# A change to a kernel

A Trainium2 kernel in raw Bass. Each change is traced through the code before it is run; then its result is given, and at the end why.

## The inputs

From the reference program:

~~~python
D_MODEL = 1024
BATCH = 1
SEQ = 128
DEPTH = 2
DEC_BATCH = 1
DEC_SEQ = 512
PAST_LEN = 128
GRID_W = 64
MIX_W = D_MODEL
N_HEADS = 4
QK_DIM = 64
V_DIM = 2 * QK_DIM
ATTN_W = N_HEADS * V_DIM
F_GROUPS = 4
F_CH = (MIX_W - ATTN_W) // F_GROUPS
FOURIER_W = F_GROUPS * F_CH
QK_W = N_HEADS * 2 * QK_DIM
IN_W = 2 * QK_W + ATTN_W + FOURIER_W
ROPE_THETA = 10000.0
Q_BLOCK = 128
D_FF = 2816
N_EXPERTS = 8
TOP_K = 2
D_FF_E = 1024
N_DENSE = (DEPTH + 1) // 2
N_MOE = DEPTH // 2
N_MOD = 6
EPS = 1e-6
kernel_name = "hybrid_diffattn_fnet_prefix_dit_step"
_drawn_inputs = setup_inputs
def setup_inputs(seed: int = 0) -> dict:
    key = jax.random.key(seed)
    ks = jax.random.split(key, 24)
    D = D_MODEL
    def nrm(k, shape, s):
        return jax.random.normal(k, shape, jnp.float32) * s
    return {
        "x_prompt": nrm(ks[0], (BATCH, SEQ, D), 1.0),
        "x_sample": nrm(ks[1], (DEC_BATCH, DEC_SEQ, D), 1.0),
        "cache_k": nrm(ks[2], (DEC_BATCH, DEPTH, PAST_LEN, N_HEADS, 2, QK_DIM), 1.0),
        "cache_v": nrm(ks[3], (DEC_BATCH, DEPTH, PAST_LEN, N_HEADS, V_DIM), 1.0),
        "c": nrm(ks[4], (DEC_BATCH, D), 1.0),
        "c_ctx": nrm(ks[5], (D,), 1.0),
        "g_attn_pre": 1.0 + nrm(ks[6], (DEPTH, D), 0.05),
        "g_attn_post": 1.0 + nrm(ks[7], (DEPTH, D), 0.05),
        "g_ffn_pre": 1.0 + nrm(ks[8], (DEPTH, D), 0.05),
        "g_ffn_post": 1.0 + nrm(ks[9], (DEPTH, D), 0.05),
        "w_ada": nrm(ks[10], (DEPTH, D, N_MOD * D), 0.5 * D ** -0.5),
        "b_ada": nrm(ks[11], (DEPTH, N_MOD * D), 0.01),
        "w_in": nrm(ks[12], (DEPTH, D, IN_W), D ** -0.5),
        "lam_params": nrm(ks[13], (DEPTH, 4, QK_DIM), 0.1),
        "g_subln": 1.0 + nrm(ks[14], (DEPTH, V_DIM), 0.05),
        "w_fnet": nrm(ks[15], (DEPTH, F_GROUPS, F_CH, F_CH), F_CH ** -0.5),
        "w_out": nrm(ks[16], (DEPTH, MIX_W, D), MIX_W ** -0.5),
        "w_gate": nrm(ks[17], (N_DENSE, D, D_FF), D ** -0.5),
        "w_up": nrm(ks[18], (N_DENSE, D, D_FF), D ** -0.5),
        "w_down": nrm(ks[19], (N_DENSE, D_FF, D), D_FF ** -0.5),
        "w_router": nrm(ks[20], (N_MOE, D, N_EXPERTS), D ** -0.5),
        "e_gate": nrm(ks[21], (N_MOE, N_EXPERTS, D, D_FF_E), D ** -0.5),
        "e_up": nrm(ks[22], (N_MOE, N_EXPERTS, D, D_FF_E), D ** -0.5),
        "e_down": nrm(ks[23], (N_MOE, N_EXPERTS, D_FF_E, D), D_FF_E ** -0.5),
    }
def setup_inputs(seed=0):
    import zlib
    import numpy as np
    out = dict(_drawn_inputs(seed))
    spreads = {}
    factors = {}
    for name, (base, spread) in spreads.items():
        noise = np.random.default_rng([zlib.crc32(name.encode()), seed]).standard_normal(out[name].shape)
        drawn = base * np.exp(spread * noise) if base else spread * noise
        out[name] = __import__('jax').numpy.asarray(drawn.astype(out[name].dtype))
    for name, factor in factors.items():
        out[name] = (out[name] * factor).astype(out[name].dtype)
    return out
~~~

## The kernel

This version passes the check below. Parts that the changes do not touch are left out, as marked.

~~~python
import itertools
import math
from contextlib import ExitStack
import numpy as np
import concourse.bass as bass
from concourse import mybir
from concourse.alu_op_type import AluOpType as ALU
F32 = mybir.dt.float32
F32R = mybir.dt.float32r
U32 = mybir.dt.uint32
I32 = mybir.dt.int32
ACT = mybir.ActivationFunctionType
AX = mybir.AxisListType
D = 1024
KC = D // 128
L = 2
T_LAT, T_CTX, PAST = 512, 128, 128
T = T_LAT + T_CTX
NT = T // 128
H, QK, V = 4, 64, 128
# ... lines 21 to 37 left out
SCALE = QK ** -0.5
HALF = T // 2
BANK = 512
# ... lines 41 to 76 left out
        self.total = [0] * 8
# ... lines 78 to 89 left out
        before, k = self.total[b], self.per.get(b, 0) if self.i is not None else 0
# ... lines 91 to 93 left out
def build(nc, dram, out):
# ... lines 95 to 101 left out
    with ExitStack() as ctx:
        def sem(name):
            return ctx.enter_context(nc.semaphore(name))
# ... lines 105 to 107 left out
        def sb(name, shape, dt=F32):
            off = top[0]
            top[0] += (int(np.prod(shape[1:])) * 4 + 31) // 32 * 32
            return at(name, shape, dt, off)
# ... lines 112 to 121 left out
        o_all = at("o_all", [128, NT, H * V], F32, act_off + half_kc)
        probs = at("probs", [128, 2, 2, T], F32, act_off + 3 * half_kc)
        o_norm = at("o_norm", [128, NT, H * V], F32, act_off + 2 * half_kc)
# ... lines 125 to 132 left out
        qT = at("qT", [128, H, T], F32, m_off + 10240)
        kT = at("kT", [128, H, T + PAST], F32, m_off + 20480)
        vt = at("vt", [128, NT + 1, H * V], F32, m_off + 32768)
        rope_t = at("rope_t", [128, T_LAT], F32, m_off + 45056)
        aT = at("aT", [128, 2, T], F32, m_off + 45056)
        q_low = at("q_low", [128, H, T], F32R, m_off + 10240)
        k_low = at("k_low", [128, H, T + PAST], F32R, m_off + 20480)
# ... lines 140 to 165 left out
        c_high = at("c_high", [128, H, PAST], F32R, gate_off + 6144)
        NCONST = 4 * 128 + 2 * T_LAT + 8 + SLOTS + 128 + NT + 2 + 2
        const_off = top[0]
        consts = sb("consts", [128, NCONST])
        ident, rot, c128, s128 = (consts[:, 128 * i:128 * (i + 1)] for i in range(4))
        cos_r, sin_r = consts[:, 512:512 + T_LAT], consts[:, 512 + T_LAT:512 + 2 * T_LAT]
        iota8 = consts[:, 512 + 2 * T_LAT:512 + 2 * T_LAT + 8]
        iota_s = consts[:, 520 + 2 * T_LAT:520 + 2 * T_LAT + SLOTS]
        tri = consts[:, 520 + 2 * T_LAT + SLOTS:520 + 2 * T_LAT + SLOTS + 128]
# ... lines 175 to 185 left out
        ssq = sb("ssq", [128, L * 40])
        msq = sb("msq", [128, L * 40])
        rstd = sb("rstd", [128, L * 40])
        part = sb("part", [128, L, NT])
        mhalf = sb("mhalf", [128, 20])
        lamt = sb("lamt", [64, L, 4])
        lam2 = sb("lam2", [64, L, 2])
# ... lines 193 to 199 stand in the diff
        sfar = sb("sfar", [128, NT * H])
        o_junk = at("o_junk", [128, V], F32, act_off + 8192)
        gcol = sb("gcol", [128, KC, 2])
        w_rt = sb("w_rt", [128, KC, E])
        rt_h = sb("rt_h", [128, KC, E], F32R)
        rt_l = sb("rt_l", [128, KC, E], F32R)
        cond = at("cond", [128, KC, 32], F32, top[0])
# ... lines 207 to 219 left out
        both = sb("both", [128, NT, E])
# ... lines 221 to 226 left out
        total = sb("total", [128, E])
# ... lines 228 to 240 left out
        hn_d = nc.dram_tensor("hn_d", (T + SLOTS, D), F32, kind="Internal").ap()
        sum_d = nc.dram_tensor("sum_d", (T + SLOTS, D), F32, kind="Internal").ap()
        list_d = nc.dram_tensor("list_d", (128 * COLS_T, 2), F32, kind="Internal").ap()
        assert top[0] <= nc.sbuf_usable_end, top[0]
        ps = ctx.enter_context(nc.psum_tensor("ps", [128, 8 * BANK], F32))
        def bank(b, lo, hi):
            return ps[:, b * BANK + lo:b * BANK + hi]
        def pair(b):
            return ps[:, b * BANK:(b + 2) * BANK].rearrange("p (a n) -> p a n", a=2)[:, :, 0:HALF]
        def wide_bank(b):
            return ps[:, b * BANK:b * BANK + T]
        def w_slot(n):
            return split_no[n] % RING
        def qk_high(l):
            n = w_slot(unit_no["in", l, 5])
            return tuple(w[n][:, :].rearrange("p (h n) -> p h n", h=H) for w in (wh, wl))
        def gate_up(b, up):
            return ps[:, b * BANK:(b + 2) * BANK].rearrange("p (a n) -> p a n", a=2)[:, :, up * COLS:(up + 1) * COLS]
        raw_landed = [sem(f"raw_landed{s}") for s in range(RING)]
        wh_ready, wl_ready = sem("wh_ready"), sem("wl_ready")
        sums_used = sem("sums_used")
        bank_full = [sem(f"bank_full{b}") for b in range(8)]
        bank_free = [sem(f"bank_free{b}") for b in range(8)]
# ... lines 264 to 276 left out
        nmax_ready, a_ready = sem("nmax_ready"), sem("a_ready")
# ... lines 278 to 309 left out
        def in_time(mx, g):
            return mx[:, 4 + g, 0:T_LAT].rearrange("p (n a) -> p a n", a=2)
        def named(p):
            return p if isinstance(p, int) else "more"
        fills = Fills()
        block = ctx.enter_context(nc.Block())
        @block.tensor
        def _(pe):
            mm = nc.tensor.matmul
            def fill(key, b):
                before = fills.next(key, b)
                if not (isinstance(before, int) and before == 0):
                    pe.wait_ge(bank_free[b], before)
            def all_read():
                for b in range(8):
                    if fills.total[b]:
                        pe.wait_ge(bank_free[b], fills.total[b])
# ... lines 327 to 335 left out
            def ada(n, b=7):
# ... lines 337 to 344 left out
                last.then_inc(bank_full[b], 1)
            def ada_turn(n, b=7):
# ... lines 347 to 353 left out
                last.then_inc(bank_full[b], 1)
            def turn_norm(l, kind, product):
                all_read()
                m = 2 * l + (kind == "pre_f")
                def turn(c):
                    b = 4 + 2 * (c % 2)
                    fill(("turn", m, c), b)
                    for t in range(NT):
                        if c == 0:
                            pe.wait_ge(z_ready, NT * m + t + 1)
                        last = nc.tensor.transpose(bank(b, t * 128, (t + 1) * 128), z[:, t, c * 128:(c + 1) * 128], ident)
                    last.then_inc(bank_full[b], 1)
# ... lines 366 to 372 left out
                pe.wait_ge(bank_free[4], fills.total[4])
                pe.wait_ge(bank_free[6], fills.total[6])
            def first_products(n, keys):
                def product(k):
                    if k == 0:
                        pe.wait_ge(wl_ready, split_no[n] + 1)
                        fill(keys[0], 0)
                        fill(keys[1], 2)
                    for j, b in ((0, 0), (1, 2)):
# ... lines 382 to 384 left out
                        if k == KC - 1:
                            last.then_inc(bank_full[b], 1)
                return product
            def router_products(k):
                if k == 0:
                    fill(("router",), 0)
                for w, xp in ((rt_h, hn_h), (rt_l, hn_h), (rt_h, hn_l)):
                    for j in range(2):
                        last = mm(bank(j, 0, HALF)[0:E], w[:, k, :], xp[:, k, j * HALF:(j + 1) * HALF],
                                  start=(k == 0 and w is rt_h and xp is hn_h), stop=(k == KC - 1 and xp is hn_l))
                if k == KC - 1:
                    last.then_inc(bank_full[0], 1)
            def proj_in(l):
                for u in range(1, 6):
                    n = unit_no["in", l, u]
                    pe.wait_ge(wl_ready, split_no[n] + 1)
                    for j in range(2):
                        c = 2 * u + j
                        b = 2 * (c % 4)
                        fill(("in", l, c), b)
                        three([bank(b, 0, HALF), bank(b + 1, 0, HALF)],
                              lambda w, k, j=j: w[:, k * COLS + j * 128:k * COLS + j * 128 + 128],
                              [(0, HALF), (HALF, T)], w_slot(n), range(KC)).then_inc(bank_full[b], 1)
                all_read()
                for c in range(2 * H):
                    pe.wait_ge(q_out if c % 2 == 0 else k_out, H * l + c // 2 + 1)
                    fill(("rot", l, c), c)
                    mm(bank(c, 0, T_LAT), rot, (qT if c % 2 == 0 else kT)[:, c // 2, 0:T_LAT],
                       start=True, stop=True).then_inc(bank_full[c], 1)
                for u in range(6, 8):
                    n = unit_no["in", l, u]
                    pe.wait_ge(wl_ready, split_no[n] + 1)
                    for t in range(NT):
                        b = (5 * (u - 6) + t) % 8
                        fill(("val", l, u - 6, t), b)
                        for k in range(KC):
                            for i, (xp, w) in enumerate(((hn_h, wh), (hn_h, wl), (hn_l, wh))):
                                last = mm(bank(b, 0, COLS), xp[:, k, t * 128:(t + 1) * 128],
                                          w[w_slot(n)][:, k * COLS:(k + 1) * COLS],
                                          start=(k == 0 and i == 0), stop=(k == KC - 1 and i == 2))
                        last.then_inc(bank_full[b], 1)
                all_read()
            def attention(l):
                pe.wait_ge(v_out, 2 * NT * (l + 1))
                pe.wait_ge(cache_landed, 32 * (l + 1))
                steps = [(h, t) for h in range(H) for t in range(NT)]
                def scores(s):
                    h, t = steps[s]
                    pe.wait_ge(rope_ready, 2 * H * l + 2 * h + 2)
# ... lines 434 to 442 stand in the diff
                        keys = ((c_high, k_low, c_high), (kh, k_low, kh))[1 - cached]
                        n_k = PAST if cached else T_LAT
# ... lines 445 to 456 stand in the diff
                    pe.wait_ge(a_ready, no + 1)
                    fill(("aT", l, s), 4)
                    for i in range(tiles):
                        last = nc.tensor.transpose(bank(4, i * 128, (i + 1) * 128), probs[:, s % 2, 0, i * 128:(i + 1) * 128], ident)
                    last.then_inc(bank_full[4], 1)
                def values(s):
                    h, t = steps[s]
                    tiles = [0, 1, 2, 3, 5] if t < 4 else [4]
                    pe.wait_ge(bank_free[4], fills.named["aT", l, s][1])
                    fill(("o", l, s), 6)
                    for i, kt in enumerate(tiles):
# ... lines 468 to 482 stand in the diff
                    pe.wait_ge(params_landed, 96)
                for i, m in enumerate((c128, s128)):
                    b = (0, 7)[i]
                    fill(("m12", l, i), b)
                    mm(bank(b, 0, 512), m, w_fn[:, :], start=True, stop=True).then_inc(bank_full[b], 1)
            def fourier(l):
                pe.wait_ge(m12_ready, 2 * (l + 1))
                pe.wait_ge(fold_ready, 2 * (l + 1))
                for g2 in range(2):
                    for t in range(NT):
                        b = 2 + (NT * g2 + t) % 6
                        fill(("z", l, t, g2), b)
                        for g in (2 * g2, 2 * g2 + 1):
                            src = fT[:, g, T_LAT:T] if t == 4 else fold[:, g, t // 2, t % 2 * 128:(t % 2 + 1) * 128]
                            last = mm(bank(b, 256 * (g % 2), 256 * (g % 2) + 256), src,
                                      m12[:, g, :, :].rearrange("p a e -> p (a e)"), start=True, stop=True)
                        last.then_inc(bank_full[b], 1)
                n = unit_no["dft", l, 0]
                pe.wait_ge(wl_ready, split_no[n] + 1)
                for g in range(G):
                    pe.wait_ge(zl_ready, 2 * NT * l + NT * (g // 2) + 4)
                    fill(("mf", l, g), g)
                    for odd in range(2):
                        for t in range(2):
                            for i in range(2):
                                for j, (zz, w) in enumerate(((z_h, wh), (z_h, wl), (z_l, wh))):
                                    col = ((2 * t + i) * 2 + odd) * 256
                                    last = mm(bank(g, odd * 256, (odd + 1) * 256), zz[:, 2 * odd + t, g, i * 128:(i + 1) * 128],
                                              w[w_slot(n)][:, col:col + 256],
                                              start=(t == 0 and i == 0 and j == 0), stop=(t == 1 and i == 1 and j == 2))
                    last.then_inc(bank_full[g], 1)
# ... lines 514 to 516 left out
                fill(("mfc", l), 4)
                for g in range(G):
                    for i in range(2):
                        for j, (zz, w) in enumerate(((z_h, dft_h), (z_h, dft_l), (z_l, dft_h))):
                            last = mm(bank(4, g * 128, (g + 1) * 128), zz[:, 4, g, i * 128:(i + 1) * 128],
                                      w[:, i * 128:(i + 1) * 128], start=(i == 0 and j == 0), stop=(i == 1 and j == 2))
                last.then_inc(bank_full[4], 1)
                pe.wait_ge(o_ready, H * NT * (l + 1))
                for h in range(H):
                    b = (6, 0, 2, 4)[h]
                    pe.wait_ge(bank_free[b + 1], fills.total[b + 1])
                    fill(("sub", l, h), b)
                    for t in range(NT):
                        last = nc.tensor.transpose(bank(b, t * 128, (t + 1) * 128), o_norm[:, t, h * V:(h + 1) * V], ident)
                    last.then_inc(bank_full[b], 1)
            def gate_rows(g):
                pe.wait_ge(gcol_ready, g + 1)
                for cond in range(2):
                    for hf in range(2):
                        b = 4 + 2 * cond + hf
                        fill(("gate_bc", g, cond, hf), b)
                        for c in range(4):
                            last = mm(bank(b, c * 128, (c + 1) * 128), gcol[:, 4 * hf + c, cond:cond + 1].broadcast_to([128, 128]),
                                      ident, start=True, stop=True)
                        last.then_inc(bank_full[b], 1)
            def proj_out(l):
                pe.wait_ge(mf_ready, 2 * G * (l + 1))
                for hf in range(2):
                    for kh in range(2):
# ... lines 546 to 549 left out
                        for t in range(NT):
# ... lines 551 to 559 left out
                            if kh == 1:
                                last.then_inc(bank_full[b], 1)
                            elif t == NT - 1:
                                last.then_inc(sums_used, 1)
            def hidden(l, blk):
                for name in ("gate", "up"):
# ... lines 566 to 569 left out
                    for j in range(2):
                        b = 2 * j
                        fill((name, blk, j), b)
                        three([bank(b, 0, HALF), bank(b + 1, 0, HALF)],
                              lambda w, kk, j=j: w[:, kk * COLS + j * 128:kk * COLS + j * 128 + 128],
                              [(0, HALF), (HALF, T)], w_slot(n), range(KC)).then_inc(bank_full[b], 1)
            def down(l, blk):
# ... lines 577 to 579 left out
                for t in range(NT):
                    for hf in range(2):
# ... lines 582 to 589 left out
                        last.then_inc(bank_full[b], 1)
# ... lines 591 to 598 left out
            def turn_rows(key, to, j, b):
# ... lines 600 to 604 left out
                last.then_inc(bank_full[b], 1)
            def first_list():
# ... lines 607 to 611 left out
                last.then_inc(bank_full[3], 1)
            def experts():
                def turn_back(t):
# ... lines 615 to 619 left out
                    last.then_inc(bank_full[b], 1)
# ... lines 621 to 624 left out
                last.then_inc(bank_full[0], 1)
# ... lines 626 to 634 left out
                mm(bank(0, NT * E, (NT + 1) * E), ones[:, :], tsel[:, :], start=True, stop=True).then_inc(bank_full[0], 1)
# ... lines 636 to 640 left out
                def turn_hidden(p, h, q, tiles):
# ... lines 642 to 648 left out
                    last.then_inc(bank_full[b], 1)
                def turn(p, h, tiles, more=True):
                    for j, (kind, q) in enumerate(EXP_UNITS):
                        w_h, w_l = wh[(S_STATIC + j) % RING], wl[(S_STATIC + j) % RING]
                        pe.wait_ge(wl_ready, S_STATIC + j + 1 + h * N_EU + p * (2 * N_EU))
                        if kind != "down":
# ... lines 655 to 658 left out
                            for st in range(tiles):
# ... lines 660 to 667 left out
                                if half:
                                    last.then_inc(bank_full[b + st], 1)
                            if not half:
                                last.then_inc(lower_used, 1)
                            elif tiles == 1:
                                pe.nop().then_inc(bank_full[b + 1], 1)
                        else:
                            pe.wait_ge(ehid_ready, q + 1 + h * EXP_BLK + p * (2 * EXP_BLK))
                            for st in range(tiles):
                                for hf in range(2):
# ... lines 678 to 686 left out
                                    if q == EXP_BLK - 1:
                                        last.then_inc(bank_full[b], 1)
                            if q < EXP_BLK - 1:
                                last.then_inc(sums_used, 1)
                            elif tiles == 1:
                                for hf in range(2):
                                    fill((named(p), h, "y", 1, hf), 6 + hf)
                                    pe.nop().then_inc(bank_full[6 + hf], 1)
# ... lines 695 to 732 left out
            mm(bank(0, 0, 2 * L), ones[0:64, :], lam2[:, :, :].rearrange("p l a -> p (l a)"),
               start=True, stop=True).then_inc(bank_full[0], 1)
# ... lines 735 to 741 left out
            for l in range(L):
# ... lines 743 to 748 left out
                first = first_products(unit_no["gate", 0, 0], [("gate", 0, j) for j in range(2)])
# ... lines 750 to 753 left out
        def full(eng, key, i=0, back=0):
            b, first, k = fills.named[key]
            first -= back * k
            eng.wait_ge(bank_full[b], first + i * k if k else first)
# ... lines 758 to 773 left out
        def free(ins, key):
            ins.then_inc(bank_free[fills.named[key][0]], 1)
        @block.sync
        def _(sp):
# ... lines 778 to 805 left out
            for l in range(L):
                first = unit_no["in", l, 0]
# ... lines 808 to 814 left out
                sp.dma_start(kT[:, :, T_LAT:T], dram["cache_k"][l]).then_inc(cache_landed, 16)
                sp.dma_start(vt[:, NT, :], dram["cache_v"][l]).then_inc(cache_landed, 16)
# ... lines 817 to 825 left out
                sp.dma_start(out["new_k"][l], kT[:, :, T:T + T_CTX]).then_inc(stored, 16)
                sp.dma_start(out["new_v"][l], vt[:, 4, :]).then_inc(stored, 16)
# ... lines 828 to 851 left out
        def _(pool):
# ... lines 853 to 856 left out
            steps = [0]
# ... lines 858 to 863 left out
            def sub_norm(l):
                for s in range(H * NT):
# ... lines 866 to 870 left out
                    pool.wait_ge(pool_step, steps[0] + 1)
                    nc.gpsimd.tensor_scalar(msq[:, c:c + 1], ssq[:, c:c + 1], 1.0 / V, sfar[:, k:k + 1], ALU.mult, ALU.add).then_inc(pool_step, 1)
                    pool.wait_ge(pool_step, steps[0] + 2)
                    nc.gpsimd.tensor_tensor(rstd[:, c:c + 1], msq[:, c:c + 1], mhalf[:, 0:1], ALU.pow).then_inc(pool_step, 1)
                    steps[0] += 3
                    pool.wait_ge(pool_step, steps[0])
                    nc.gpsimd.tensor_scalar(o_norm[:, t, h * V:(h + 1) * V], o_all[:, t, h * V:(h + 1) * V], rstd[:, c:c + 1], None,
                                            ALU.mult).then_inc(o_ready, 1)
            def rsqrt(l, kind, width, no, count=1, eps=EPS):
# ... lines 880 to 883 left out
                pool.wait_ge(pool_step, steps[0])
                nc.gpsimd.tensor_tensor(rstd[:, c:c + count], msq[:, c:c + count], mhalf[:, 0:count], ALU.pow).then_inc(rstd_ready, 1)
            def half_sums(l):
# ... lines 887 to 889 left out
                pool.wait_ge(pool_step, steps[0])
            def rsqrt_mixed(l, t):
# ... lines 892 to 895 left out
                pool.wait_ge(pool_step, steps[0])
# ... lines 897 to 1004 left out
        def _(act):
            def split(k):
# ... lines 1007 to 1010 left out
                nc.scalar.copy(wh[s][:, :], raw[n % RING][:, :]).then_inc(wh_ready, 1)
            def square(l, kind, src, t, to):
                c = stat_col(l, kind, t)
                nc.scalar.activation(to[:, t, :], src[:, t, :], ACT.Square, accum_out=ssq[:, c:c + 1]).then_inc(ssq_ready, 1)
            def normalise(l, kind, t):
                act.wait_ge(rstd_ready, stat_no(l, kind, t))
                c = stat_col(l, kind, t)
                nc.scalar.activation(z[:, t, :], x[:, t, :], ACT.Copy, scale=rstd[:, c:c + 1]).then_inc(z_ready, 1)
            def mixed_square(l, hf, t):
# ... lines 1020 to 1022 left out
                nc.scalar.activation(junk2[:, t, hf * 512:(hf + 1) * 512], bank(b, 0, 512), ACT.Square,
                                     accum_out=ssq[:, c:c + 1] if hf else part[:, l, t:t + 1]).then_inc(ssq_ready if hf else half_ready, 1)
# ... lines 1025 to 1042 left out
            def norm_high(l, kind):
# ... lines 1044 to 1046 left out
                for c in range(KC):
                    b = fills.named["turn", m, c][0]
# ... lines 1049 to 1051 left out
                    nc.scalar.activation(nrm_v[:, c % 2, 0:T_LAT], bank(b, 0, T_LAT), ACT.Identity,
                                         bias=modc[:, l, sh * KC + c, 0:1], scale=mulc[:, m, c, 0:1]).then_inc(nrm_v_ready, 1)
                    act.wait_ge(nrm_v_ready, KC * m + c + 1)
                    act.wait_ge(nrm_c_ready, KC * m + c + 1)
                    nc.scalar.copy(hn_h[:, c, :], nrm_v[:, c % 2, :]).then_inc(nrm_h_ready, 1)
# ... lines 1057 to 1070 left out
            nc.scalar.copy(dft_h[:, :], consts[:, 256:512]).then_inc(act_const, 1)
            nc.scalar.copy(rt_h[:, :, :], w_rt[:, :, :]).then_inc(act_const, 1)
            full(act, ("lam",))
            free(nc.scalar.activation(lame[:, :, :].rearrange("p l a -> p (l a)"), bank(0, 0, 2 * L), ACT.Exp), ("lam",))
# ... lines 1075 to 1081 left out
            for l in range(L):
# ... lines 1083 to 1085 left out
                for u in range(6):
                    ahead(unit_no["in", l, u])
                    for j in range(2):
                        c = 2 * u + j
                        if c < 4:
                            full(act, ("in", l, c))
                            nc.scalar.activation(qT[:, c, :].rearrange("p (a n) -> p a n", a=2), pair(2 * (c % 4)), ACT.Copy,
                                                 scale=-SCALE).then_inc(q_out, 1)
                            act.wait_ge(q_out, H * l + c + 1)
                            act.nop().then_inc(bank_free[2 * (c % 4)], 1)
                        if c >= 8:
                            full(act, ("in", l, c))
                            nc.scalar.copy(fT[:, c - 8, :].rearrange("p (a n) -> p a n", a=2), pair(2 * (c % 4))).then_inc(f_out, 1)
# ... lines 1099 to 1102 left out
                nc.scalar.copy(c_high[:, :, :], kT[:, :, T_LAT:T]).then_inc(qk_cast, 1)
                for c in range(2 * H):
                    act.wait_ge(rope_ready, 2 * H * l + c + 1)
                    src = (qT if c % 2 == 0 else kT)[:, c // 2, 0:T_LAT]
                    nc.scalar.copy((qh if c % 2 == 0 else kh)[:, c // 2, :], src).then_inc(qk_cast, 1)
                def turned(s):
                    full(act, ("aT", l, s))
                    if s >= 2:
                        full(act, ("o", l, s - 2))
                    w = T if s % NT < 4 else 128
                    free(nc.scalar.copy(aT[:, s % 2, 0:w], bank(4, 0, w)), ("aT", l, s))
                def o_square(s):
                    h, t = divmod(s, NT)
                    c = stat_col(l, "sub") + t * H + h
                    b, count, _ = fills.named["o", l, s]
                    act.wait_ge(bank_free[b], count)
                    if H * NT * l + s:
# ... lines 1120 to 1141 stand in the diff
                act.wait_ge(stored, 32 * (l + 1))
                for g2 in range(2):
                    for t in range(NT):
                        full(act, ("z", l, t, g2))
                        nc.scalar.copy(z_h[:, t, 2 * g2:2 * g2 + 2, :], bank(2 + (NT * g2 + t) % 6, 0, 512).rearrange("p (g e) -> p g e", g=2)).then_inc(zh_ready, 1)
                ahead(unit_no["dft", l, 0])
                act.wait_ge(o_ready, H * NT * (l + 1))
                for g in range(G):
                    full(act, ("mf", l, g))
                    nc.scalar.copy(in_time(mx_h, g), bank(g, 0, T_LAT).rearrange("p (a n) -> p a n", a=2)).then_inc(mf_h_ready, 1)
                full(act, ("mfc", l))
                nc.scalar.copy(mx_h[:, 4:8, T_LAT:T], bank(4, 0, 512).rearrange("p (g n) -> p g n", g=4)).then_inc(mf_h_ready, 1)
                for h in range(H):
                    act.wait_ge(sub_v_ready, H * l + h + 1)
                    nc.scalar.copy(mx_h[:, h, :], sub_v[:, h % 2, :]).then_inc(sub_h_ready, 1)
# ... lines 1157 to 1175 left out
                def high(blk):
                    for j in range(2):
                        act.wait_ge(hv_ready, 2 * blk + j + 1)
                        nc.scalar.copy(hid_h[:, j, :], sg[:, j, :]).then_inc(hid_h_ready, 1)
# ... lines 1180 to 1195 left out
            def exp_split(j, p, h):
                m = N_STATIC + j
                act.wait_ge(raw_landed[m % RING], 16 * (m // RING + 1) + (h + p * 2) * (16 * N_EU // RING))
                nc.scalar.copy(wh[(S_STATIC + j) % RING][:, :], raw[m % RING][:, :]).then_inc(wh_ready, 1)
            for j in range(RING):
                exp_split(j, 0, 0)
            nc.scalar.copy(ident_r[:, :], ident).then_inc(ident_r_ready, 1)
            for t in range(NT):
                full(act, ("ht", t))
                b = fills.named["ht", t][0]
                nc.scalar.copy(hrow[:, t, :], ps[:, b * BANK:b * BANK + D]).then_inc(ht_ready, 1)
# ... lines 1207 to 1209 left out
                if t == 2:
                    act.wait_ge(gexp_ready, 1)
                    nc.scalar.activation(gexp[:, :], gdif[:, :], ACT.Exp).then_inc(gexp_ready, 1)
            def rows_high(key, to, j, p=0):
                turned_by(act, (key, "xg", j), p)
                b = fills.named[key, "xg", j][0]
                nc.scalar.copy(xg[to][:, 2 * j:2 * j + 2, 0, :], bank(b, 0, 2 * SLOTS).rearrange("p (c n) -> p c n", c=2)).then_inc(xh_ready, 1)
# ... lines 1217 to 1221 left out
            def turn(p, h, more=True, nxt=True):
                for q in range(EXP_BLK):
# ... lines 1224 to 1238 left out
                    nc.scalar.copy(ehid_h[:, :, :].rearrange("p a n -> p (a n)"), bank(2 * (q % 2), 0, 2 * SLOTS)).then_inc(ehid_h_ready, 1)
# ... lines 1240 to 1250 left out
                nc.scalar.copy(gslot[:, :], tab[:, two(p * 4 + 2 * h), 1]).then_inc(gslot_taken, 1)
# ... lines 1252 to 1257 left out
                for st in range(2):
                    for hf in range(2):
                        turned_by(act, (named(p), h, "y", st, hf), p)
                        nc.scalar.activation(yrow[:, st, hf * 512:(hf + 1) * 512], bank(4 + 2 * st + hf, 0, 512), ACT.Copy,
                                             scale=gslot[:, st:st + 1]).then_inc(yrow_ready, 1)
# ... lines 1263 to 1277 left out
            for t in range(NT):
                act.wait_ge(sum_here[t], 16)
                c = stat_col(1, "post_f", t)
                nc.scalar.activation(junk2[:, t, :], eacc[:, t, :], ACT.Square, accum_out=ssq[:, c:c + 1]).then_inc(ssq_ready, 1)
        @block.vector
        def _(dve):
            v = nc.vector
            chain = [0]
            def link(ins):
                chain[0] += 1
                ins.then_inc(dve_step, 1)
                dve.wait_ge(dve_step, chain[0])
            def ada_row(l, u):
                full(dve, ("ada_row", l, u))
                b = fills.named["ada_row", l, u][0]
                free(v.tensor_copy(arow[:, :], ps[:, b * BANK:b * BANK + COLS]), ("ada_row", l, u))
            def ada_col(l, u):
                full(dve, ("ada_col", l, u))
                b = fills.named["ada_col", l, u][0]
                free(v.tensor_tensor(modc[:, l, 2 * u:2 * u + 2, :], bank(b, BANK - 4, BANK).rearrange("p (j a) -> p j a", j=2),
                                     vcol[:, l, V_BADA + 2 * u:V_BADA + 2 * u + 2].unsqueeze(2).broadcast_to([128, 2, 2]),
                                     ALU.add), ("ada_col", l, u))
            def ada_done(l, u):
                b, count, _ = fills.named["ada_col", l, u]
# ... lines 1302 to 1326 left out
            def norm_low(l, kind):
# ... lines 1328 to 1330 left out
                def context(c):
# ... lines 1332 to 1334 left out
                    b = fills.named["turn", m, c][0]
                    v.tensor_scalar(nrm_v[:, c % 2, T_LAT:T], bank(b + 1, 0, T_CTX), mulc[:, m, c, 1:2],
# ... lines 1337 to 1345 left out
            def tail(l, kind, produce):
                for t in range(NT + 1):
                    if t < NT:
                        produce(t)
                    if t:
                        residual(l, kind, t - 1)
            def attention(l):
                def drain_o(s):
                    h, t = divmod(s, NT)
                    full(dve, ("o", l, s))
                    free(v.tensor_copy(o_all[:, t, h * V:(h + 1) * V], bank(6, 0, V)), ("o", l, s))
# ... lines 1357 to 1365 stand in the diff
                    w = T if t < 4 else T_CTX
                    for m in range(2):
                        b, count, _ = fills.named["score", l, s, m]
                        dve.wait_ge(bank_free[b], count)
                    link(v.reciprocal(rsum[:, :], ssum[:, 1, t, h:h + 1]))
# ... lines 1371 to 1390 stand in the diff
                    b = (0, 7)[i]
                    v.tensor_scalar(m12[:, :, i, :], bank(b, 0, 512).rearrange("p (g e) -> p g e", g=G),
                                    1.0 if i == 0 else -1.0, None, ALU.mult).then_inc(m12_ready, 1)
                    dve.wait_ge(m12_ready, 2 * l + i + 1)
                    dve.nop().then_inc(bank_free[b], 1)
            def fourier(l):
                for g2 in range(2):
# ... lines 1398 to 1406 left out
                for g in range(G):
                    dve.wait_ge(mf_h_ready, 5 * l + g + 1)
                    v.tensor_tensor(in_time(mx_l, g), bank(g, 0, T_LAT).rearrange("p (a n) -> p a n", a=2), in_time(mx_h, g).bitcast(F32), ALU.subtract).then_inc(mf_ready, 1)
# ... lines 1410 to 1412 left out
                v.tensor_tensor(mx_l[:, 4:8, T_LAT:T], bank(4, 0, 512).rearrange("p (g n) -> p g n", g=4),
                                mx_h[:, 4:8, T_LAT:T].bitcast(F32), ALU.subtract).then_inc(mf_ready, 4)
# ... lines 1415 to 1420 left out
                for h in range(H):
                    full(dve, ("sub", l, h))
                    b = fills.named["sub", l, h][0]
                    if h >= 2:
                        dve.wait_ge(mxa_ready, H * l + h - 1)
                    v.tensor_scalar(sub_v[:, h % 2, :], ps[:, b * BANK:b * BANK + T], gsub[:, l:l + 1], None, ALU.mult).then_inc(sub_v_ready, 1)
# ... lines 1427 to 1499 left out
            def route():
# ... lines 1501 to 1529 left out
                for t in range(NT):
                    ins = v.tensor_scalar(pick[:, t, :], iota_s, slot_c[:, t:t + 1], None, ALU.is_equal)
                ins.then_inc(pick_ready, 1)
# ... lines 1533 to 1665 left out
            for l in range(L):
# ... lines 1667 to 1671 left out
                for c in range(4, 8):
                    b = 2 * (c % 4)
                    full(dve, ("in", l, c))
                    v.tensor_copy(kT[:, c - 4, 0:HALF], bank(b, 0, HALF)).then_inc(dve_step, 1)
                    v.tensor_copy(kT[:, c - 4, HALF:T_LAT], bank(b + 1, 0, T_LAT - HALF)).then_inc(dve_step, 1)
                    chain[0] += 2
                    dve.wait_ge(dve_step, chain[0])
                    v.tensor_copy(kT[:, c - 4, T:T + T_CTX], bank(b + 1, T_LAT - HALF, HALF)).then_inc(k_out, 1)
# ... lines 1680 to 1694 left out
                v.tensor_tensor(k_low[:, :, T_LAT:T], kT[:, :, T_LAT:T], c_high[:, :, :].bitcast(F32), ALU.subtract).then_inc(qk_low, 1)
# ... lines 1696 to 1709 left out
                for u in range(2):
                    for t in range(NT):
                        full(dve, ("val", l, u, t))
                        v.tensor_copy(vt[:, t, u * 256:(u + 1) * 256], bank((5 * u + t) % 8, 0, 256)).then_inc(v_out, 1)
# ... lines 1714 to 1744 left out
                def summed(t):
                    rs = (2 * t, 2 * t + 1)
                    add_down(N_BLK - 1, rs)
                    for r in rs:
                        dve.wait_ge(bank_free[4 + r % 4], fills.named["down", N_BLK - 1, r][1])
# ... lines 1750 to 1781 left out
    both = np.stack(dft(T_LAT))[:, :T_LAT // 2].reshape(2, 2, 128, T_LAT // 2, 2)
# ... lines 1783 to 1797 left out
        return np.concatenate(parts, axis=2).transpose(1, 0, 2).reshape(128, UNIT)
# ... lines 1799 to 1855 left out
~~~

## The check

Each version is built for the chip and then run in the instruction-level simulator with its race detector on. The run must end, and the outputs must be finite and agree with the reference within bounds. A version can fail by a data race, a semaphore race, a deadlock, NaN or inf, wrong values, a read of memory that it has not written, or a refusal by the build. The simulator fills memory that was never written with NaN and refuses most reads of bytes that still belong to an earlier tile. The race detector takes semaphore waits and drains, with what follows from them, as order. Queue order serves between TensorE's matmuls and transposes, except in the row-tile case below; on another engine it does not order a compute instruction's write after an earlier compute instruction's read, whatever the distance. It also counts as data races, when nothing orders them, two engines on one PSUM bank and 32-partition quadrant, reads included; two matmuls from different row tiles of one tiling mode into one bank and quadrant; and two Pool instructions in which different Q7 cores both read or both write the same 16 partitions, the cores being counted from each operand's start partition. A wait on an engine's compute instruction covers its earlier compute instructions. Most reads of SBUF or PSUM bytes last written under another tensor's name are refused, padding included.

## Change 1, to the kernel above

~~~diff
--- before.py
+++ after.py
@@ -193,7 +193,7 @@
         lame = sb("lame", [128, L, 2])
         nlam = sb("nlam", [128, L])
         gsub = sb("gsub", [128, L])
-        smn = sb("smn", [128, 2])
+        smn = sb("smn", [128, 2, 2])
         ssum = sb("ssum", [128, 2, NT, H])
         rsum = sb("rsum", [128, 1])
         coef = sb("coef", [128, 1])
@@ -434,9 +434,10 @@
                     pe.wait_ge(qk_low, (2 * H + 1) * l + 2 * h + 3)
                     if t == 4:
                         for m in range(2):
-                            fill(("score", l, s, m), 2 * m)
-                            mm(bank(2 * m, 0, T_CTX), qT[64 * m:64 * m + 64, h, T_LAT:T], kT[64 * m:64 * m + 64, h, T:T + T_CTX],
-                               start=True, stop=True).then_inc(bank_full[2 * m], 1)
+                            b = 2 * m
+                            fill(("score", l, s, m), b)
+                            mm(bank(b, 0, T_CTX), qT[64 * m:64 * m + 64, h, T_LAT:T], kT[64 * m:64 * m + 64, h, T:T + T_CTX],
+                               start=True, stop=True).then_inc(bank_full[b], 1)
                         return
                     qh, kh = qk_high(l)
                     for cached in range(2):
@@ -445,12 +446,13 @@
                         for i, (q, k) in enumerate(zip((qh, qh, q_low), keys)):
                             lo = T_LAT if cached and k is k_low else 0
                             for m in range(2):
+                                b = 2 * m
                                 if not cached and i == 0:
-                                    fill(("score", l, s, m), 2 * m)
-                                last = mm(bank(2 * m + cached, 0, n_k), q[64 * m:64 * m + 64, h, t * 128:(t + 1) * 128],
+                                    fill(("score", l, s, m), b)
+                                last = mm(bank(b + cached, 0, n_k), q[64 * m:64 * m + 64, h, t * 128:(t + 1) * 128],
                                           k[64 * m:64 * m + 64, h, lo:lo + n_k], start=(i == 0), stop=(i == 2))
                                 if cached and i == 2:
-                                    last.then_inc(bank_full[2 * m], 1)
+                                    last.then_inc(bank_full[b], 1)
                 def turn_probs(s):
                     no = 20 * l + s
                     tiles = 5 if s % NT < 4 else 1
@@ -468,15 +470,13 @@
                         last = mm(bank(6, 0, V), aT[:, s % 2, i * 128:(i + 1) * 128], vt[:, kt, h * V:(h + 1) * V],
                                   start=(i == 0), stop=(i == len(tiles) - 1))
                     last.then_inc(bank_full[6], 1)
-                for s in range(len(steps)):
-                    scores(s)
-                    if s >= 2:
-                        values(s - 2)
-                    if s:
-                        turn_probs(s - 1)
-                values(len(steps) - 2)
-                turn_probs(len(steps) - 1)
-                values(len(steps) - 1)
+                for s in range(len(steps) + 3):
+                    if s < len(steps):
+                        scores(s)
+                    if 2 <= s < len(steps) + 2:
+                        turn_probs(s - 2)
+                    if s >= 3:
+                        values(s - 3)
                 all_read()
             def channel_transform(l):
                 if l == 1:
@@ -1120,22 +1120,21 @@
                         act.wait_ge(osq_ready, H * NT * l + s)
                     nc.scalar.activation(o_junk[:, :], o_all[:, t, h * V:(h + 1) * V], ACT.Square,
                                          accum_out=ssq[:, c:c + 1]).then_inc(osq_ready, 1)
-                for s in range(H * NT):
+                for s in range(H * NT + 2):
                     h, t = divmod(s, NT)
-                    for m in range(2):
-                        act.wait_ge(nmax_ready, 40 * l + 2 * s + m + 1)
-                        src = wide_bank(2 * m) if t < 4 else bank(2 * m, 0, T_CTX)
-                        dst = probs[:, s % 2, m, 0:T] if t < 4 else probs[:, s % 2, m, 0:T_CTX]
-                        if s >= 2 and m == 0:
-                            full(act, ("aT", l, s - 2))
-                        free(nc.scalar.activation(dst, src, ACT.Exp, bias=smn[:, m:m + 1], scale=-1.0,
-                                                  accum_out=ssum[:, m, t, h:h + 1]), ("score", l, s, m))
-                    if s >= 3:
-                        o_square(s - 3)
-                    if s:
-                        turned(s - 1)
-                o_square(H * NT - 3)
-                turned(H * NT - 1)
+                    if s < H * NT:
+                        for m in range(2):
+                            act.wait_ge(nmax_ready, 40 * l + 2 * s + m + 1)
+                            src = wide_bank(2 * m) if t < 4 else bank(2 * m, 0, T_CTX)
+                            dst = probs[:, s % 2, m, 0:T] if t < 4 else probs[:, s % 2, m, 0:T_CTX]
+                            if s >= 2 and m == 0:
+                                full(act, ("aT", l, s - 2))
+                            free(nc.scalar.activation(dst, src, ACT.Exp, bias=smn[:, s % 2, m:m + 1], scale=-1.0,
+                                                      accum_out=ssum[:, m, t, h:h + 1]), ("score", l, s, m))
+                    if s >= 2:
+                        turned(s - 2)
+                    if s >= 4:
+                        o_square(s - 4)
                 o_square(H * NT - 2)
                 o_square(H * NT - 1)
                 ahead(unit_no["dft", l, 0], 1)
@@ -1357,9 +1356,9 @@
                 def lowest(s, m):
                     full(dve, ("score", l, s, m))
                     if s % NT < 4:
-                        ins = v.tensor_reduce(smn[:, m:m + 1], wide_bank(2 * m), AX.X, ALU.min)
+                        ins = v.tensor_reduce(smn[:, s % 2, m:m + 1], wide_bank(2 * m), AX.X, ALU.min)
                     else:
-                        ins = v.tensor_reduce(smn[:, m:m + 1], bank(2 * m, 0, T_CTX), AX.X, ALU.min)
+                        ins = v.tensor_reduce(smn[:, s % 2, m:m + 1], bank(2 * m, 0, T_CTX), AX.X, ALU.min)
                     ins.then_inc(nmax_ready, 1)
                 def difference(s):
                     h, t = divmod(s, NT)
@@ -1371,20 +1370,20 @@
                     link(v.tensor_scalar(coef[:, :], ssum[:, 0, t, h:h + 1], rsum[:, 0:1], nlam[:, l:l + 1], ALU.mult, ALU.mult))
                     p0, p1 = probs[:, s % 2, 0, 0:w], probs[:, s % 2, 1, 0:w]
                     v.scalar_tensor_tensor(out=p0, in0=p1, scalar=coef[:, 0:1], in1=p0, op0=ALU.mult, op1=ALU.add).then_inc(a_ready, 1)
-                for s in range(H * NT):
-                    lowest(s, 0)
-                    lowest(s, 1)
+                for s in range(H * NT + 1):
+                    if s >= 4:
+                        drain_o(s - 4)
+                    if s < H * NT:
+                        lowest(s, 0)
+                        lowest(s, 1)
                     if s == NT - 1:
                         halves = fT[:, :, 0:T_LAT].rearrange("p g (a n) -> p g a n", a=2)
                         v.tensor_tensor(fold[:, :, 0, :], halves[:, :, 0, :], halves[:, :, 1, :], ALU.add).then_inc(fold_ready, 1)
                         v.tensor_tensor(fold[:, :, 1, :], halves[:, :, 0, :], halves[:, :, 1, :], ALU.subtract).then_inc(fold_ready, 1)
                     if s:
                         difference(s - 1)
-                    if s >= 2:
-                        drain_o(s - 2)
-                difference(H * NT - 1)
-                drain_o(H * NT - 2)
-                drain_o(H * NT - 1)
+                for s in range(H * NT - 3, H * NT):
+                    drain_o(s)
             def channel_transform(l):
                 for i in range(2):
                     full(dve, ("m12", l, i))
~~~

### Trace

1. Hunks in order.
- `smn` goes from `[128, 2]` to `[128, 2, 2]`.
- PE `scores`: `2 * m` becomes a local `b`; banks 0 to 3.
- PE loop: scores(s), turn_probs(s-2), values(s-3) over 23 trips; banks 0-3, 4/5 and 6, buffers `probs` and `aT`.
- ACT loop: 22 trips; exp(s) with bias `smn[:, s % 2, m:m + 1]`, turned(s-2), o_square(s-4).
- DVE `lowest`: writes `smn[:, s % 2, m:m + 1]`.
- DVE loop: 21 trips; drain_o(s-4), lowest(s), difference(s-1), then drain_o(17..19).

2. Space. `sb` rounds `int(np.prod(shape[1:])) * 4` up to 32. Old `smn` took 8 bytes, hence 32; new takes 16, hence 32. `top[0]` and every later offset stay where they were, `cond` at `top[0]` included.

3. Operands. `smn[:, s % 2, m:m + 1]` is a `[128, 1]` slice, four bytes per partition at a 4-byte multiple. It serves as tensor_reduce output and as a ScalarE per-partition bias, the same shapes as before. In the `scores` hunk `b = 2 * m` gives banks 0 and 2, and `b + cached` gives 1 and 3: identical addresses. Row tiles m=0 and m=1 therefore still have separate banks.

4. Coverage of the loops, with 20 steps.
- PE: scores 0..19 for s<20; turn_probs at s=2..21 gives 0..19; values at s=3..22 gives 0..19.
- ACT: exp 0..19; turned at s=2..21 gives 0..19; o_square at s=4..21 gives 0..17, and the two retained lines add 18 and 19.
- DVE: lowest 0..19; difference at s=1..20 gives 0..19; drain_o at s=4..20 gives 0..16, then `range(H * NT - 3, H * NT)` gives 17, 18, 19.
Each is done once and in ascending order, so `nmax_ready`, `a_ready`, `osq_ready` and the bank counts keep their numbering.

5. First trips, looking for a cycle.
- PE s=0, 1: scores(0), then scores(1) after exp(0) frees banks 0 and 2.
- DVE: lowest(0), lowest(1), difference(0), lowest(2) and so on. ACT: exp(0), exp(1).
- PE s=2: scores(2) after exp(1), then turn_probs(0), needing `a_ready` 1 from difference(0) at DVE trip 1.
- ACT s=2: exp(2) needs lowest(2) and `full(act, ("aT", l, 0))`, which PE trip 2 supplies; turned(0) follows.
- PE s=3: scores(3) after exp(2); turn_probs(1) after turned(0) and difference(1) at DVE trip 2; values(0) after turned(0).
- DVE s=4: drain_o(0) needs values(0) from PE trip 3.
Every need points to an earlier trip or an earlier place in the same trip.

6. Middle trip, s=10.
- PE: scores(10) needs exp(9). turn_probs(8) needs difference(8), DVE trip 9, and turned(7), ACT trip 9. values(7) needs turned(7) and drain_o(6), DVE trip 10.
- DVE trip 10: drain_o(6) needs values(6), PE trip 9. Then lowest(10) needs scores(10), which PE issues before values(7). difference(9) needs exp(9).
- ACT trip 10: exp(10) needs lowest(10) and aT(8), which PE issues after scores(10). turned(8) needs aT(8) and o(6), PE trip 9. o_square(6) needs drain_o(6).
Could drain_o(6) ahead of lowest(10) block scores(10)? No: scores(10) waits only for score frees, and values(6) precedes scores(10) on PE, itself waiting for turned(6) at ACT trip 8 and drain_o(5) at DVE trip 9. The chain descends.

7. Tail.
- PE 20: turn_probs(18) after difference(18) (DVE 19) and turned(17) (ACT 19); values(17) after drain_o(16) (DVE 20).
- DVE 20: drain_o(16) needs values(16), PE 19; then difference(19).
- ACT 20: turned(18) needs aT(18) and o(16), available at PE 20 and 19.
- PE 21: turn_probs(19), then values(18), needing drain_o(17), which needs values(17).
- ACT 21: turned(19) needs aT(19) and o(17); o_square(17) needs drain_o(17).
- PE 22: values(19) needs turned(19) and drain_o(18).
No wait is left without its increment.

8. Does the second exp overwrite `probs` too early, now that transposes run a step later? exp(s) writes slot s%2, last used by step s-2. `if s >= 2 and m == 0: full(act, ("aT", l, s - 2))` waits for the transpose that read it, and that transpose waited `a_ready` of step s-2, so difference(s-2) has also read p1 and written p0. The m=1 exp comes behind that wait. Both slots are covered.

9. `aT` has two slots. turned(s) overwrites the slot of s-2, and `if s >= 2: full(act, ("o", l, s - 2))` waits for values(s-2), its reader. turned(s-2) now may run beside values(s-3), but these use opposite parities. values itself waits `fills.named["aT", l, s][1]`, the count of turned(s); turn_probs(s-2) filled before values(s-3) changes the build order of bank 4 and bank 6 fills against each other, not within either bank.

10. `smn` reuse: lowest(s+2, m) writes the slot exp(s, m) read. It first waits on score(s+2, m), which PE filled after `bank_free` of exp(s+1, m); that ACT wait covers exp(s, m). exp(s) itself waits `40 * l + 2 * s + m + 1`, so the slot is written before it is read. The layer boundary is behind `all_read()`.

11. PSUM. Scores rewrite banks 0/1 or 2/3 only after the exp of the previous step, itself after the reduce. Transposes use `bank(4, i * 128, ...)` for up to five tiles, banks 4 and 5, released by turned. Values use bank 6, released by drain_o. The three groups never meet; the Trainium skill's PSUM page, which makes two engines in one bank and quadrant an error, is respected.

12. Same-engine hazards. On DVE, `coef` and `rsum` are rewritten by the next difference: `link(v.reciprocal(...))` waits for itself and thereby for the earlier scalar_tensor_tensor, before `coef` is written. The reciprocal's overwrite of `rsum` follows the linked `coef` operation that read it. `ssum` is read after the `bank_free` waits on both exps. On ACT, `o_junk` is guarded by the `osq_ready` wait, and o_all's read by `act.wait_ge(bank_free[b], count)`.

13. The fold at s=4 now has drain_o(0) rather than drain_o(1) before it. The placement of `fold` is left out; it still follows lowest(4) and difference(2), the same score and exp waits as before. Only proof of values(1) is lost, whose reads are `aT` and `vt`. Nothing printed ties these to `fold`.

14. Weighing. No cycle, missing count or unguarded reuse was found; the remaining doubt is unseen aliasing around the fold. The riskiest new access is the later transpose of `probs[:, s % 2, 0, ...]` against exp two steps on, closed by `full(act, ("aT", l, s - 2))`. The forecast is a pass.

Verdict before the run: it passes the check (chance of passing: 92 in 100).

### Result

The version passed the check.

## Why change 1 passed

A near version failed with a data race:

~~~text
PsumBankConflict: PSUM bank conflict (core 0): DVE READ(ps) and the earlier PE WRITE(ps) both use PSUM bank 1, partitions 0-31, and nothing orders them: the earlier instruction is PE instruction #970 and engine DVE is only synchronized with PE instructions through #958.
Prior Instruction I-1273 :  PE Matmult out=[dt.float32@ps_set+896:[[4096, 128], [1, 128]]] in=[dt.float32r@c_high_105_set:[[512, 64], [1, 128]], dt.float32r@q_low_77_set+128:[[2560, 64], [1, 128]]] start_tensor_calc=False stop_tensor_calc=True tile_size=(64, 128) tile_position=(0, 0)  update:S[bank_full2]++1
[cut]
~~~

From that version to this one (the hunks that bear on the fault; 4 others are left out):

~~~diff
--- before.py
+++ after.py
@@ -248,9 +248,6 @@
         def pair(b):
             return ps[:, b * BANK:(b + 2) * BANK].rearrange("p (a n) -> p a n", a=2)[:, :, 0:HALF]
-        def score_bank(s, m):
-            return ((0, 3), (2, 5))[s % 2][m]
-        def score_at(s, m):
-            lo = score_bank(s, m) * BANK - s % 2 * PAST
-            return ps[:, lo:lo + T_LAT + PAST]
+        def wide_bank(b):
+            return ps[:, b * BANK:b * BANK + T]
         def w_slot(n):
             return split_no[n] % RING
@@ -450,9 +447,8 @@
                             lo = T_LAT if cached and k is k_low else 0
                             for m in range(2):
-                                b = score_bank(s, m)
+                                b = 2 * m
                                 if not cached and i == 0:
                                     fill(("score", l, s, m), b)
-                                first = b * BANK + (0, T_LAT, 0, -PAST)[2 * (s % 2) + cached]
-                                last = mm(ps[:, first:first + n_k], q[64 * m:64 * m + 64, h, t * 128:(t + 1) * 128],
+                                last = mm(bank(b + cached, 0, n_k), q[64 * m:64 * m + 64, h, t * 128:(t + 1) * 128],
                                           k[64 * m:64 * m + 64, h, lo:lo + n_k], start=(i == 0), stop=(i == 2))
                                 if cached and i == 2:
@@ -1358,11 +1353,11 @@
                     h, t = divmod(s, NT)
                     full(dve, ("o", l, s))
-                    free(v.tensor_copy(o_all[:, t, h * V:(h + 1) * V], bank(7, 128, 128 + V)), ("o", l, s))
+                    free(v.tensor_copy(o_all[:, t, h * V:(h + 1) * V], bank(6, 0, V)), ("o", l, s))
                 def lowest(s, m):
                     full(dve, ("score", l, s, m))
                     if s % NT < 4:
-                        ins = v.tensor_reduce(smn[:, s % 2, m:m + 1], score_at(s, m), AX.X, ALU.min)
+                        ins = v.tensor_reduce(smn[:, s % 2, m:m + 1], wide_bank(2 * m), AX.X, ALU.min)
                     else:
-                        ins = v.tensor_reduce(smn[:, s % 2, m:m + 1], bank(score_bank(s, m), 0, T_CTX), AX.X, ALU.min)
+                        ins = v.tensor_reduce(smn[:, s % 2, m:m + 1], bank(2 * m, 0, T_CTX), AX.X, ALU.min)
                     ins.then_inc(nmax_ready, 1)
                 def difference(s):
~~~

The place most easily broken is PSUM bank 1, where the cached-key scores of m=0 land. Here `b = 2 * m` with `bank(b + cached, 0, n_k)` gives m=0 banks 0 and 1 and m=1 banks 2 and 3 at every step with `t < 4`; steps with `t == 4` use banks 0 and 2 alone. `fill(("score", l, s, m), b)` therefore makes step s+1 wait for the exp of step s, which frees that bank count and itself waits on `nmax_ready` from `lowest(s, m)`.

The near version alternated `((0, 3), (2, 5))[s % 2][m]`. For m=0, even steps with `t < 4` read ps columns 0 to 639; odd steps put cached m=0 scores at 2 * 512 - 128 = 896, inside bank 1. The fill for an odd step counted bank 2, so it did not wait for the even step's readers of bank 1.

The message fits: I-1273 writes `ps_set+896`, reads `c_high` and `q_low+128` (h 0, t 1, so step 1) and raises `bank_full2`. PE #970 is 12 after #958, as the last m=0 matmuls of adjacent steps are. The DVE read is cut from the message; likely it is `lowest(0, 0)`. The deciding rule, two engines unordered in one bank and quadrant, stands in the message and in the Trainium skill's PSUM page, disjoint columns included.

On a chip. No chip run of this version is shown, and a pass in the simulator leaves that open.

The trace in hindsight. The forecast was right. Step 11 decided it: scores return to banks 0/1 or 2/3 only after the previous exp, itself after the reduce, and the groups 0-3, 4/5 and 6 stay apart.

Step 6 is false in "waits only for score frees": `scores` also waits on `rope_ready` and `qk_low`, for layer 0 at s=10 to reach 6 and 7. Step 13 is false in "Only proof of values(1) is lost": the old PE order also put turn_probs(2) ahead of scores(4), so its completion is no longer implied; turned(1) goes too.

Step 10 used `all_read()` as printed. Step 13 rested on the left-out address of `fold`; the run settles that doubt for the checker only.

To carry over. When score tiles are moved or alternated between PSUM banks, list every bank each write and read spans and check that the fill's semaphore covers the readers of all of them, not only the bank that names the fill.
